# A change to a kernel

A Trainium2 kernel in raw Bass. Each change is traced through the code before it is run; then its result is given, and at the end why.

## The inputs

From the reference program:

~~~python
D_MODEL = 1024
BATCH = 1
SEQ = 512
DEPTH = 1
MOBA_HEADS = 8
MOBA_HEAD_DIM = 64
MOBA_BLOCK = 256
MOBA_TOPK = 3
MOBA_Q_CHUNK = 16
MOBA_WIDTH = MOBA_HEADS * MOBA_HEAD_DIM
DIFF_HEADS = 4
DIFF_HEAD_DIM = 64
DIFF_Q_BLOCK = 128
DIFF_WIDTH = DIFF_HEADS * 2 * DIFF_HEAD_DIM
N_BRANCHES = 2
IN_COLS = 3 * MOBA_WIDTH + 3 * DIFF_WIDTH + N_BRANCHES * D_MODEL
D_FF = -(-8 * D_MODEL // (3 * 256)) * 256
NORM_EPS = 1e-6
SUBLN_EPS = 1e-5
ALIBI_MAX_BIAS = 8.0
NEG = -1e30
CHUNK = 64
N_MEM = 256
MEM_HEADS = 4
MEM_HEAD_DIM = D_MODEL // MEM_HEADS
MIX_WIDTH = D_MODEL
HG_WIDTH = MIX_WIDTH // 2
HG_HEADS = 4
HG_HEAD_DIM = HG_WIDTH // HG_HEADS
SB_WIDTH = MIX_WIDTH - HG_WIDTH
SB_HEADS = 8
SB_HEAD_DIM = SB_WIDTH // SB_HEADS
SB_BLOCK = 128
D_FF_2 = 2816
IN_COLS_2 = 4 * HG_WIDTH + 3 * SB_WIDTH
EPS = 1e-6
_drawn_inputs = setup_inputs
def setup_inputs(seed=0):
    out = dict(first_inputs(seed))
    for name, value in second_inputs(seed + 1).items():
        if name != "x":
            out[name + "_2"] = value
    return out
def setup_inputs(seed=0):
    import zlib
    import numpy as np
    out = dict(_drawn_inputs(seed))
    spreads = {}
    factors = {'lam_q1': 8.0,
     'ffn1_norm_2': 8.0,
     'mix_norm_2': 4.5,
     'hg_gnorm_2': 8.0,
     'sb_gnorm_2': 46.897,
     'mem_q_norm_2': 8.0,
     'mem_kv_norm_2': 8.0,
     'ffn2_norm_2': 25.719}
    for name, (base, spread) in spreads.items():
        noise = np.random.default_rng([zlib.crc32(name.encode()), seed]).standard_normal(out[name].shape)
        drawn = base * np.exp(spread * noise) if base else spread * noise
        out[name] = __import__('jax').numpy.asarray(drawn.astype(out[name].dtype))
    for name, factor in factors.items():
        out[name] = (out[name] * factor).astype(out[name].dtype)
    return out
~~~

## The kernel

This version passes the check below. Parts that the changes do not touch are left out, as marked.

~~~python
import math
from contextlib import ExitStack
import numpy as np
import concourse.bass as bass
from concourse import mybir
F32 = mybir.dt.float32
F32R = mybir.dt.float32r
U32 = mybir.dt.uint32
ALU = mybir.AluOpType
ACT = mybir.ActivationFunctionType
AX = mybir.AxisListType
P = 128
T = 512
D = 1024
KD = D // P
# ... lines 16 to 18 left out
NRAW = 4
NSPL = 3
NTILE = 23
LEVELS = (64, 32, 16, 8, 4, 2, 1)
# ... lines 23 to 32 left out
PARTS = ((3, 2), (1, 0))
# ... lines 34 to 38 left out
COL, ROWS = {}, 0
for _name, _n in GAINS:
    COL[_name] = ROWS
# ... lines 42 to 51 left out
    def inc(self, name, key=None, by=1):
        n = self.count[name] = self.count.get(name, 0) + by
        if key is not None:
            self.value[name, key] = n
        return self.handle.get(name), by
    def at(self, name, key):
        return self.handle.get(name), self.value.get((name, key), 0)
# ... lines 59 to 62 left out
        self.engine, self.passed = engine, {}
    def wait_ge(self, sem, value):
        if sem is not None and self.passed.get(sem.name, 0) < value:
            self.passed[sem.name] = value
            self.engine.wait_ge(sem, value)
class Blank:
    def wait_ge(self, *a, **k):
        return self
# ... lines 71 to 74 left out
class Ring:
    def __init__(self, items):
        self.free = [(i, ()) for i in items]
        self.slot, self.after = {}, {}
    def take(self, key):
        self.slot[key], self.after[key] = self.free.pop(0)
    def give(self, key, *after):
        assert all(i != self.slot[key] for i, _ in self.free)
        self.free.append((self.slot[key], after))
# ... lines 84 to 87 left out
class Plan:
    def __init__(self, total):
        self.total = total
# ... lines 91 to 97 stand in the diff
    def dma(self):
        self.step("weight_dma", self.n_dma)
        self.n_dma += 1
    def split_to(self, n):
# ... lines 102 to 116 stand in the diff
            self.step("mm", len(self.groups) - 1, k)
        if ahead:
            self.split_to(n + cnt + NSPL)
        return [("mm", n + i) for i in range(cnt)]
    def bank(self, key):
        self.banks.take(key)
        return key
    def square(self, acc, c, src, cols, ev):
# ... lines 125 to 135 left out
    def feed(self, gen, c, gcol, free):
        key = ("n", gen)
        self.step("feed", gen, c, gcol + c, free)
        if gen in SUMMED:
# ... lines 140 to 148 left out
    def rstd(self, key, acc, ev, ones, eps, cols=T):
# ... lines 150 to 152 left out
        self.tiles.take(("R", key))
# ... lines 154 to 157 left out
    def norm(self, gen):
        if gen not in self.held:
            self.held[gen] = True
            self.rstd(("n", gen), None if gen in SUMMED else ("n", gen), ("acc_last", ("n", gen)), "onesD", 0)
        return ("n", gen)
# ... lines 163 to 174 stand in the diff
        return [self.normed(gen, p[0], b, mm, *p[3:]) for p, b, mm in zip(ps, banks, mms)]
    def turn(self, src, ev, dst, n):
        self.bank(("tb", dst))
# ... lines 178 to 182 left out
    def split_tile(self, src, ev, buf, gen, n):
        self.step("split_tile", src, ev, buf, gen, n, self.gfree if buf == "G" else self.hfree)
    def scores(self, u, i, q, k):
        slope = [DIFF_S[u - 4]] * 2 if u >= 4 else MOBA_S[2 * u:2 * u + 2]
        free = [self.held.get(("L", half), ()) for half in range(2)]
        for half in range(2):
            self.bank(("sc", (u, half), i))
        self.step("scores", u, i, slope, q, k, free)
        for half in range(2):
            self.banks.give(("sc", (u, half), i), ("lg", ((u, half), i)))
    def turn_probs(self, u, name, parts, ev, lo=LO):
        bank = self.bank(("tp", u, name))
        free = [e for _, _, PT in parts for e in self.held.get(("PT", PT), ())]
# ... lines 196 to 205 left out
        for half in range(2):
            self.tiles.take(("bias", (u, half)))
        self.scores(u, 3, q, k)
        self.scores(u, 2, q, k)
        for half in range(2):
            self.step("peak", (u, half), half, 0)
        yield
        for half in range(2):
# ... lines 214 to 219 left out
        for half in range(2):
            self.tiles.give(("bias", (u, half)), ("lg", ((u, half), 0)))
        for half in range(2):
            self.step("peak", (u, half), half, 1)
        yield "first"
        for half in range(2):
            self.step("exps", (u, half), half, 1)
        for part in range(2):
# ... lines 228 to 233 left out
        bank = ("ub", u)
# ... lines 235 to 269 left out
        self.tiles.give(("R", key), ("y", key))
# ... lines 271 to 273 left out
        def step():
            for r in sorted(running, key=lambda r: {"first": 0, None: 1, "last": 2}[r[1]]):
                r[1] = next(r[0], running)
            running[:] = [r for r in running if r[1] is not running]
# ... lines 278 to 290 left out
    def ffn(self, gen, gate, g0, up, u0, down, evac, third0):
        R = None
        for n, (f0, nf) in enumerate(THIRDS):
            G = third0 + n
            for f in range(nf):
# ... lines 296 to 299 left out
                if n == f == 0 and gen in SUMMED:
                    sums = iter(range(-1, KD))
                    def before():
# ... lines 303 to 305 left out
                    mg, mu = self.mtiles([sg, su], ("H", gen, 0), [bg, bu], before=before)
                    before()
                elif n == f == 0:
                    mg, mu = self.mtiles([sg, su], ("H", gen, 0), [bg, bu])
                else:
                    mg, = self.mtiles([sg], ("H", gen, 0), [bg])
                t, go = self.normed(gen, ("gt", key), bg, mg, 1.0, "Silu")
                R = self.norm(gen)
                self.step("gate_r", key, go, R)
                if not n == f == 0:
                    mu, = self.mtiles([su], ("H", gen, 0), [bu])
                self.step("gate_up", key, mu, bu)
                self.banks.give(bu, ("gu", key))
                self.split_tile(("gt", key), ("gu", key), "G", G, f)
                self.tiles.give(("gt", key), ("xl", ("G", G, f)))
# ... lines 321 to 327 stand in the diff
                mm, = self.mtiles([(down, f0, nf, mt * P)], ("G", G, 0), [b])
                evac(n, mt, b, mm)
            self.gfree = (mm,)
    def post_norm(self, gen, outs, acc, acc_ev, gcol, nextcol, heads):
        cols = [u * 256 + d * P for u in heads for d in range(2)]
        made = [self.memory_mtile(cols[0])]
        self.rstd(("post", gen), acc, acc_ev, "onesD", 0)
        free = self.hfree
# ... lines 336 to 343 left out
        self.tiles.give(("R", ("post", gen)), ("post", (gen, KD - 1)))
        for i, u in enumerate(heads):
            self.memory_pair(("mk", u), made[2 * i:2 * i + 2])
    def memory_mtile(self, c0, ahead=True):
        b = self.bank(("mb", c0))
        mm, = self.mtiles([("mem_w_kv_2", 0, KD, c0)], ("M", 0, 0), [b], 256, ahead=ahead)
# ... lines 350 to 352 left out
        for d, (b, mm) in enumerate(made):
            self.step("memory_pair", key, d, b, mm)
            self.banks.give(b, ("mp", (key, d)))
    def add_x(self, gen, scale, nextcol):
        free = self.hfree
        def evac(mt, b, mm, part=0, last=True):
            before = ("x", (gen, mt, part - 1)) if part else ("x", (gen - 1, mt))
            self.step("add_x", gen, mt, b, mm, scale, before, None if last else part)
            self.banks.give(b, ("x", (gen, mt)) if last else ("x", (gen, mt, part)))
            if last:
                self.feed(gen, mt, nextcol, free)
        return evac
    def half_ffn(self, gen, gu, down, nextcol, third0):
        evac = []
        def down_evac(n, mt, b, mm):
            if not evac:
# ... lines 369 to 375 stand in the diff
        rest = list(rest)
        def before():
            fn = rest.pop(0) if rest else None
            if fn is not None:
                fn()
        for first, n in GROUPS:
            banks = [self.bank(("ob", gen, mt)) for mt in range(first, first + n)]
            mms = self.mtiles([(name, 0, KD, mt * P) for mt in range(first, first + n)], ("G", G, 0), banks, before=before)
            for i, mm in enumerate(mms):
                evac(first + i, banks[i], mm)
        self.gfree = (mm,)
# ... lines 387 to 421 left out
        self.tiles.give(("R", "mem"), ("mr", 0))
    def first_block(self, turn):
# ... lines 424 to 434 left out
        mem = self.memory_in()
# ... lines 436 to 447 left out
            def project(i):
                if u == 0 and i == 2:
                    gate(*early[0])
                    return None
                if u == 0 and i == 0:
                    return self.hgroup(0, ps[0:2], lambda: next(turn, None))
                if u == 0:
                    more_consts()
                    return self.hgroup(0, ps[2:3])
                if u == 4 and i == 2:
                    more_small()
                if (ORDER.index(u), i) in MEM_AT:
                    next(mem, None)
                return self.hgroup(0, [ps[i]])
            return [lambda i=i: project(i) for i in range(3)], lambda done: self.softmax_unit(u, *done)
        self.pipeline([unit(u) for u in ORDER], [lambda g=g: gate(*g) and None for g in early[1:]])
        for _ in mem:
# ... lines 465 to 469 left out
            self.split_tile(key, ev, "H", "m", c)
            self.tiles.give(key, ("xl", ("H", "m", c)))
            ready.append(c)
        merged = []
        for mt in range(KD):
# ... lines 475 to 482 left out
                mm, = self.mtiles([(name, 0, 4, mt * P)], ("G", 0, 4 * br), [b])
# ... lines 484 to 494 left out
        self.gfree = (mm,)
        outs = []
        for first, n in GROUPS:
# ... lines 498 to 506 left out
        self.hfree = (mm,)
        self.post_norm(1, outs, "oacc1", ev, COL["norm_mix_post_g"], COL["norm_ffn_pre_g"], (0, 1))
        outs, state = [], []
        def evac(third, mt, b, mm):
            key = ("o", 2, mt)
            if third == 0:
                self.tiles.take(key)
            self.step("down", key, third, b, mm)
            ev = ("dn", (mt, third))
            self.banks.give(b, ev)
            if third == 2:
                outs.append((key, ev))
                state.append(self.square("oacc2", mt, key, T, ev))
# ... lines 520 to 522 left out
        free = [self.held.get(("L", half), ()) for half in range(2)]
# ... lines 524 to 528 left out
    def stick_unit(self, u, q, k, vr):
        self.stick_part(u, 0, q, k)
        v = self.turn(*vr, ("tv", u), 4)
        yield
        self.step("stick_exp", u, 0)
# ... lines 534 to 551 stand in the diff
        self.tiles.give(v[0], mm)
        ev = self.square(key, 0, bank, T, mm)
# ... lines 554 to 558 left out
    def prepare(self, u, n, q, f):
# ... lines 560 to 599 left out
        kt = self.turn(("kd", u), ("kd", u), ("kt", u), 3)
# ... lines 601 to 608 left out
        bank = self.bank(("gub", u))
        mm = ("go", u)
# ... lines 611 to 622 left out
        self.tiles.give(g, ("og", u))
# ... lines 624 to 626 left out
        free = self.held.get(("L", u % 2), ())
# ... lines 628 to 651 left out
    def second_block(self):
        self.half_ffn(2, "ffn1_w_gu_2", "ffn1_w_down_2", COL["mix_norm_2"], 4)
        self.out_gate = [None] * 4
# ... lines 655 to 672 stand in the diff
                self.mem_v[u] = (("mv", u), ("mp", (("mv", u), 1)))
# ... lines 674 to 680 stand in the diff
            def project(d):
                if u < 3 and d == 1:
                    turned(u)
                if u == 3 and d == 0:
                    half(3, 0)
                return self.hgroup(4, [(("mqr", u, d), "mem_w_q_2", u * 256 + d * P, 0.0625)])
            return [lambda d=d: project(d) for d in range(2)], lambda done: self.memory_unit(u, *done)
        step = self.pipeline([memory(u) for u in range(4)], [lambda: half(3, 1)], True)
# ... lines 689 to 727 stand in the diff
    def run(self):
        self.step("first_consts")
        self.tiles.take("gain0")
        self.bank("gain0")
        self.step("gain0")
        self.tiles.give("gain0", ("g0", 0))
# ... lines 734 to 743 left out
        turn = self.turns()
        for _ in range(EARLY):
            next(turn)
# ... lines 747 to 752 stand in the diff
    def tile(self, key):
        return self.mem["TS"][:, self.plan.tiles.slot[key], :]
    def bank(self, key):
        return self.mem["PS"][self.plan.banks.slot[key]]
# ... lines 757 to 764 left out
    def tile_free(self, key):
        return self.plan.tiles.after[key]
    def bank_free(self, key):
        return self.plan.banks.after[key]
    def x_hi(self, xs, k, cols):
# ... lines 770 to 775 stand in the diff
    return slice(PO[j], PO[j] + P * (4 - j))
def turned(m, bk, parts):
# ... lines 778 to 785 left out
    i, half = b
    c, n = {3: (SLO[3], T), 2: (SLO[0], T), 1: (SLO[1], 256)}[i]
    return m["L"][half][:, c:c + n - cut], bk[:, 0:n - cut]
def tensor_program(e, sg, plan, m):
    g, at = Gate(e), Homes(plan, m)
    ident = m["ident"]
    def wait_all(events):
        for ev in events:
            g.wait_ge(*sg.at(*ev))
    def gain0():
        bk = at.bank("gain0")
        g.wait_ge(*sg.at("ident", 0))
        g.wait_ge(*sg.at("d_first", 0))
        e.transpose(bk[:, 0:KD], at.tile("gain0")[0:KD, 0:P], ident[0:KD, 0:KD]).then_inc(*sg.inc("g0", 0))
# ... lines 800 to 808 left out
        bk, f = at.bank(("tx", c)), (c % 2) * P
# ... lines 810 to 815 left out
    def memory_turn(c):
        v = at.tile(("ml", c)).rearrange("p (i f) -> p i f", i=2)
        bk = at.bank(("mt", c))
        g.wait_ge(*sg.at(f"d_mem{c}", c))
        wait_all(at.bank_free(("mt", c)))
        for a in range(2):
            for j in range(2):
# ... lines 823 to 834 stand in the diff
            g.wait_ge(*sg.at("xh", (xs[0], xs[1], xs[2] + k)))
            e.matmul(bk, wh, xh, start=k == 0, stop=False)
            g.wait_ge(*sg.at("lo", n + i))
            e.matmul(bk, wl, xh, start=False, stop=False)
# ... lines 839 to 845 stand in the diff
        if c == 0:
            wait_all(at.bank_free(("stat", key)))
        e.matmul(at.bank(("stat", key)), m["onesD"], at.tile((key, c)), start=c == 0, stop=c == KD - 1).then_inc(
            *(sg.inc("ssq", (key, c)) if c < KD - 1 else sg.inc("stat", key)))
    def rstd(key, acc, ev, ones, eps, cols):
        if acc is None:
            return
        bk = at.bank(("stat", key))
        g.wait_ge(*sg.at(*(("ones", 0) if ones == "onesD" else ("const", 0))))
# ... lines 855 to 857 left out
    def turn(src, ev, dst, n):
        bk, t = at.bank(("tb", dst)), at.tile(src)
# ... lines 860 to 868 left out
        for half in range(2):
# ... lines 870 to 874 left out
        bk, c = at.bank(("tp", u, name)), 0
        g.wait_ge(*sg.at(*ev))
        wait_all(at.bank_free(("tp", u, name)))
        for half, j, _ in parts:
# ... lines 879 to 913 left out
        H, E, bk = LEVELS[n], at.tile(("E", u, n)), at.bank(("lv", u, n))
# ... lines 915 to 923 left out
        bk, F, Q = at.bank(("dg", u)), at.tile(f[0]), at.tile(q[0])
# ... lines 925 to 932 left out
        bk, K, V = at.bank(("kv", u)), at.tile(kt[0]), at.tile(v[0])
# ... lines 934 to 941 left out
        bk, V, St, B, At = at.bank(("gub", u)), at.tile(v[0]), at.tile(("St", u)), at.tile(("B", u)), m["AT"][:, u % 2, :]
# ... lines 943 to 953 left out
        bk, kv = at.bank(("ms", u, p)), at.tile(("mk", u))
# ... lines 955 to 964 left out
    def memory_probs(u, j, free):
        bk, L = at.bank(("mj", u, j)), m["L"][u % 2]
# ... lines 967 to 971 left out
    def memory_values(u, d, v):
        bk, V, PT = at.bank(("mo", 2 * u + d)), at.tile(v[0]), m["PT"][u % 2]
        g.wait_ge(*sg.at(*v[1]))
        wait_all(at.bank_free(("mo", 2 * u + d)))
        for j in range(2):
            g.wait_ge(*sg.at("mq", (u, j)))
# ... lines 978 to 1006 stand in the diff
def scalar_program(e, sg, plan, m):
    g, at = Gate(e), Homes(plan, m)
    G, S, X = m["G"], m["SM"], m["X"]
    tables = []
    def wait_all(events):
        for ev in events:
            g.wait_ge(*sg.at(*ev))
    def explog():
# ... lines 1015 to 1026 stand in the diff
        wait_all(free)
        e.activation(m["HH"][:, c, :], X[:, c, :], ACT.Copy, scale=G[:, gcol:gcol + 1]).then_inc(*sg.inc("xh", ("H", gen, c)))
    def square(acc, home, src, cols, ev):
        g.wait_ge(*sg.at(*ev))
        wait_all(at.tile_free(home))
        e.activation(at.tile(home)[:, 0:cols], at.view(src)[:, 0:cols], ACT.Square).then_inc(*sg.inc("sq", home))
    def rstd(key, acc, ev, ones, eps, cols):
        bk, r = at.bank(("stat", key))[:, 0:cols], at.tile(("R", key))[:, 0:cols]
        explog()
        g.wait_ge(*sg.at("stat", key))
        g.wait_ge(*sg.at("ones", 0))
        wait_all(at.tile_free(("R", key)))
# ... lines 1039 to 1050 stand in the diff
        e.activation(at.tile(key), at.bank(bank), ACT.Copy).then_inc(*sg.inc("pl", key))
    def turn(src, ev, dst, n):
        g.wait_ge(*sg.at("tn", dst))
        wait_all(at.tile_free(dst))
        e.activation(at.tile(dst)[:, 0:n * P], at.bank(("tb", dst))[:, 0:n * P], ACT.Copy).then_inc(*sg.inc("td", dst))
    def split_tile(src, ev, buf, gen, n, free):
# ... lines 1057 to 1073 left out
        st, L = m["ST"][:, half, :], m["L"][half]
# ... lines 1075 to 1105 left out
        e.activation(v, v, ACT.Exp, scale=-1.0).then_inc(*sg.inc("sw", (u, part)))
# ... lines 1107 to 1111 left out
    def prepare(u, n, q, f):
        E = at.tile(("E", u, n))
# ... lines 1114 to 1116 left out
    def k_decay(u, f):
        E = at.tile(("kd", u))
# ... lines 1119 to 1131 left out
    def memory_scores(u, p, q0, q1, free, tot):
        L, st, bk = m["L"][u % 2], m["ST"][:, u % 2, :], at.bank(("ms", u, p))
# ... lines 1134 to 1136 left out
        for a in range(2):
            i = 2 * p + a
            o = e.activation(L[:, i * 256:(i + 1) * 256], bk[:, a * 256:(a + 1) * 256], ACT.Exp,
                             bias=st[:, 4 + i:5 + i], accum_out=st[:, 8 + i:9 + i])
        o.then_inc(*sg.inc("me", (u, p)))
    def memory_probs(u, j, free):
# ... lines 1143 to 1167 stand in the diff
        if i:
            y = m["O"][h][:, i, a * T:(a + 1) * T]
# ... lines 1170 to 1180 stand in the diff
def vector_program(e, sg, plan, m):
    g, at = Gate(e), Homes(plan, m)
    G, S, X = m["G"], m["SM"], m["X"]
    def wait_all(events):
        for ev in events:
            g.wait_ge(*sg.at(*ev))
    def gain0():
        g.wait_ge(*sg.at("g0", 0))
        e.tensor_copy(G[:, 0:KD], at.bank("gain0")[:, 0:KD]).then_inc(*sg.inc("gain", 0))
# ... lines 1190 to 1192 left out
    def small_terms():
# ... lines 1194 to 1216 left out
        e.reduce_sum(S[:, 25:26], lam[:, 2, :], axis=AX.X).then_inc(*sg.inc("lam", 0))
        g.wait_ge(*sg.at("st_b", 1))
        e.tensor_tensor(S[:, 28:29], S[:, 27:28], S[:, 26:27], ALU.subtract).then_inc(*sg.inc("st_v"))
        g.wait_ge(*sg.last("st_v"))
        e.tensor_scalar(S[:, 29:30], S[:, 28:29], -LAM_INIT, None, ALU.add).then_inc(*sg.inc("small", 0))
    def consts(i):
        if i == 2:
            g.wait_ge(*sg.at("ident", 0))
# ... lines 1225 to 1234 stand in the diff
        e.tensor_copy(X[:, c, :], at.bank(("tx", c))).then_inc(*sg.inc("x", (0, c)))
    def feed(gen, c, gcol, free):
        g.wait_ge(*sg.at("xh", ("H", gen, c)))
        g.wait_ge(*sg.at("x", (gen, c)))
        e.scalar_tensor_tensor(m["HL"][:, c, :], X[:, c, :], G[:, gcol:gcol + 1], m["HH"][:, c, :].bitcast(F32),
                               ALU.mult, ALU.subtract).then_inc(*sg.inc("xl", ("H", gen, c)))
    def square_last(acc, c, cols):
# ... lines 1242 to 1244 left out
        e.tensor_tensor(a, a, s, ALU.add).then_inc(*sg.inc("acc_last", acc))
    def rstd(key, acc, ev, ones, eps, cols):
        bk, R, a = at.bank(("stat", key))[:, 0:cols], at.tile(("R", key))[:, 0:cols], at.tile(("Ra", key))[:, 0:cols]
        g.wait_ge(*sg.at("rs", key))
        wait_all(at.tile_free(("Ra", key)))
        e.scalar_tensor_tensor(a, R, 4.0, R, ALU.mult, ALU.mult).then_inc(*sg.inc("rv"))
        g.wait_ge(*sg.last("rv"))
# ... lines 1252 to 1258 stand in the diff
        e.scalar_tensor_tensor(at.tile(key), at.bank(bank), scale, at.tile(("R", R)), ALU.mult, ALU.mult).then_inc(*sg.inc("pj", key))
    def split_tile(src, ev, buf, gen, n, free):
        g.wait_ge(*sg.at("xh", (buf, gen, n)))
        g.wait_ge(*sg.at(*ev))
        wait_all(free)
        e.tensor_tensor(m[buf + "L"][:, n, :], at.view(src), m[buf + "H"][:, n, :].bitcast(F32), ALU.subtract).then_inc(
# ... lines 1265 to 1282 left out
        for half in range(2):
# ... lines 1284 to 1287 left out
            e.tensor_tensor_reduce(out=m["L"][half][:, rows_of(i)], in0=at.bank(("sc", key, i))[:, 0:n],
                                   in1=at.tile(("bias", key))[:, 384 - i * P:T], scale=1.0, scalar=-3.0e38,
                                   op0=ALU.add, op1=ALU.max, accum_out=m["ST"][:, half, i:i + 1]).then_inc(*sg.inc("lg", (key, i)))
# ... lines 1291 to 1295 left out
        st, L, c = m["ST"][:, half, :], m["L"][half], PARTS[part][-1]
# ... lines 1297 to 1304 left out
        st, L, c = m["ST"][:, half, :], m["L"], PARTS[part][-1]
# ... lines 1306 to 1344 left out
        t, mt = at.tile(key), key[2]
# ... lines 1346 to 1356 left out
        e.scalar_tensor_tensor(y, y, G[:, gcol:gcol + 1], at.tile(("R", ("post", gen))), ALU.mult, ALU.mult).then_inc(
            *sg.inc("post", (gen, c)))
# ... lines 1359 to 1389 left out
    def prepare(u, n, q, f):
        H = LEVELS[n]
        E, K, Q = (blocks(at.tile(x), 2 * H) for x in (("E", u, n), f[0], q[0]))
# ... lines 1393 to 1398 left out
        H = LEVELS[n]
# ... lines 1400 to 1408 left out
    def k_decay(u, f):
        E = at.tile(("kd", u))
# ... lines 1411 to 1423 left out
        bk, St, tot = at.bank(("kv", u)), at.tile(("St", u)), m["ST"][:, u % 2, 0:4]
# ... lines 1425 to 1432 left out
    def out_gate(u, gate, gev):
        y = at.tile(("y", ("g", u)))
        g.wait_ge(*sg.at("y", ("g", u)))
        g.wait_ge(*sg.at(*gev))
        e.tensor_tensor(y, y, at.tile(gate), ALU.mult).then_inc(*sg.inc("og", u))
    def memory_scores(u, p, q0, q1, free, tot):
        st, bk = m["ST"][:, u % 2, :], at.bank(("ms", u, p))
# ... lines 1440 to 1444 left out
    def memory_scaled(u):
        L, st = m["L"][u % 2], m["ST"][:, u % 2, :]
# ... lines 1447 to 1452 left out
        o.then_inc(*sg.inc("mn", u))
    def add_half(key, b, mm):
# ... lines 1455 to 1475 stand in the diff
        if i == 0:
            y = m["O"][h][:, 0, a * T:(a + 1) * T]
            g.wait_ge(*sg.at("fR", h))
            g.wait_ge(*sg.at("oc", (h, KD - 1)))
            e.tensor_scalar(y, y, m["ST"][:, h, 0:1], None, ALU.mult).then_inc(*sg.inc("ov", (h, a)))
    todo = dict(gain0=gain0, gain1=gain1, small_terms=small_terms, consts=consts, split=split, turn_x=turn_x, feed=feed,
                square_last=square_last, rstd=rstd, normed=normed, split_tile=split_tile, memory_lo=memory_lo, memory_r=memory_r,
                memory_pair=memory_pair, scores=scores, peak=peak, scaled=scaled, combine=combine, turn_probs=turn_probs,
# ... lines 1484 to 1490 stand in the diff
def pool_program(e, sg, plan, m):
    g, at = Gate(e), Homes(plan, m)
    def wait_all(events):
        for ev in events:
            g.wait_ge(*sg.at(*ev))
    def fill(ap, value):
        e.memset(ap, value).then_inc(*sg.inc("fill"))
        g.wait_ge(*sg.last("fill"))
# ... lines 1499 to 1558 left out
        e.tensor_tensor(t, t, at.tile(("R", R)), ALU.mult).then_inc(*sg.inc("gr", key))
    def prepare(u, n, q, f):
        H = LEVELS[n]
        B, E = blocks(at.tile(("B", u)), 2 * H), blocks(at.tile(("E", u, n)), 2 * H)
        edge = B[:, :, H - 1:H].to_broadcast([P, T // (2 * H), H])
        g.wait_ge(*sg.at("dB", u))
        wait_all(at.tile_free(("E", u, n)))
        e.tensor_tensor(E[:, :, 0:H], edge, B[:, :, 0:H], ALU.subtract)
        e.tensor_tensor(E[:, :, H:2 * H], B[:, :, H:2 * H], edge, ALU.subtract).then_inc(*sg.inc("eb", (u, n)))
    def k_decay(u, f):
        B, E = blocks(at.tile(("B", u)), P), blocks(at.tile(("kd", u)), P)
# ... lines 1570 to 1583 stand in the diff
def sync_program(e, sg, plan, m, dram, out):
    g, at = Gate(e), Homes(plan, m)
# ... lines 1586 to 1588 left out
    def wait_all(events):
        for ev in events:
            g.wait_ge(*sg.at(*ev))
# ... lines 1592 to 1594 left out
    def gain0():
        e.dma_start(at.tile("gain0")[0:KD, 0:P], rows("norm_mix_pre_g")).then_inc(*sg.inc("d_first", 0, 16))
    def load_x(c):
# ... lines 1598 to 1602 left out
    def small_loads():
        t = at.tile("small")
        wait_all(at.tile_free("small"))
        for i, (name, n) in enumerate(GAINS[1:]):
            a = COL[name] - KD
            e.dma_start(t[a:a + n, 0:P], rows("hg_lb_raw_2" if name == "lb" else name)).then_inc(*sg.inc(f"d_gain{i}", i, 16))
        lam = t[:, P:P + 256].rearrange("p (k f) -> p k f", k=4)
# ... lines 1610 to 1616 stand in the diff
        e.dma_start(m["RAW"][:, n % NRAW, 0:kt, :], src).then_inc(*sg.inc(f"d_raw{n % NRAW}", n, 16))
    def memory_load(c):
# ... lines 1619 to 1629 stand in the diff
    for h in range(2):
        for i in range(2):
# ... lines 1632 to 1637 left out
        mem = {}
        mem["RAW"] = sb("RAW", [P, NRAW, KD, P])
        mem["WH"] = sb("WH", [P, NSPL, KD, P], F32R)
        mem["WL"] = sb("WL", [P, NSPL, KD, P], F32R)
# ... lines 1642 to 1646 left out
        mem["X"] = sb("X", [P, KD, T])
# ... lines 1648 to 1661 left out
        mem["G"] = sb("G", [P, 128])
        mem["eps"] = sb("eps", [P, 2])
# ... lines 1664 to 1714 left out
~~~

## The check

Each version is built for the chip and then run in the instruction-level simulator with its race detector on. The run must end, and the outputs must be finite and agree with the reference within bounds. A version can fail by a data race, a semaphore race, a deadlock, NaN or inf, wrong values, a read of memory that it has not written, or a refusal by the build. The simulator fills memory that was never written with NaN and refuses most reads of bytes that still belong to an earlier tile. The race detector takes semaphore waits and drains, with what follows from them, as order. Queue order serves between TensorE's matmuls and transposes, except in the row-tile case below; on another engine it does not order a compute instruction's write after an earlier compute instruction's read, whatever the distance. It also counts as data races, when nothing orders them, two engines on one PSUM bank and 32-partition quadrant, reads included; two matmuls from different row tiles of one tiling mode into one bank and quadrant; and two Pool instructions in which different Q7 cores both read or both write the same 16 partitions, the cores being counted from each operand's start partition. A wait on an engine's compute instruction covers its earlier compute instructions. Most reads of SBUF or PSUM bytes last written under another tensor's name are refused, padding included.

## Change 1, to the kernel above

~~~diff
--- before.py
+++ after.py
@@ -91,7 +91,7 @@
         self.steps, self.weights, self.groups = [], [], []
         self.tiles, self.banks = Ring(range(NTILE)), Ring(range(8))
         self.n_dma = self.n_split = 0
-        self.held, self.hfree, self.gfree = {}, (), ()
+        self.held, self.hfree, self.gfree, self.due = {}, (), (), []
         self.run()
     def step(self, *a):
         self.steps.append(a)
@@ -102,15 +102,15 @@
         while self.n_split < min(self.total, n):
             while self.n_dma < min(self.total, self.n_split + NRAW):
                 self.dma()
-            self.step("split", self.n_split)
+            self.step("split", self.n_split, self.hfree)
             self.n_split += 1
             if self.n_dma < self.total:
                 self.dma()
-    def mtiles(self, specs, xs, banks, cols=T, ahead=True, before=None, col0=0):
+    def mtiles(self, specs, xs, banks, cols=T, ahead=True, before=None):
         n, cnt, kt = len(self.weights), len(specs), specs[0][2]
         self.weights += specs
         self.split_to(n + NSPL)
-        self.groups.append((n, cnt, xs, banks, cols, kt, col0))
+        self.groups.append((n, cnt, xs, banks, slice(0, cols), kt))
         for k in range(kt):
             if before:
                 before()
@@ -163,12 +163,20 @@
     def end_norm(self, gen, *after):
         self.hfree = (("mm", len(self.weights) - 1),)
         self.tiles.give(("R", ("n", gen)), *after)
-    def normed(self, gen, key, bank, mm, scale=1.0, func=None):
+    def normed(self, gen, key, bank, mm, scale=1.0, func=None, later=False):
         R = self.norm(gen)
         self.tiles.take(key)
-        self.step("normed", key, bank, mm, scale, func, R)
+        self.step("normed", key, bank, mm, scale, R)
         self.banks.give(bank, ("pj", key))
+        if func and later:
+            self.due.append((key, func))
+        elif func:
+            self.step("func", key, func)
         return key, ("fn", key) if func else ("pj", key)
+    def due_funcs(self):
+        for a in self.due:
+            self.step("func", *a)
+        self.due = []
     def hgroup(self, gen, ps, before=None):
         banks = [self.bank(("pb", key)) for key, *_ in ps]
         mms = self.mtiles([(name, 0, KD, c0) for _, name, c0, *_ in ps], ("H", gen, 0), banks, ahead=len(ps) > 1, before=before)
@@ -321,7 +329,7 @@
             if n == 2:
                 self.end_norm(gen, ("pj", ("gt", (G, nf - 1))), ("gr", (G, nf - 1)))
             if n == 2 and gen == 5:
-                self.last_down(down, f0, nf, G)
+                self.last_down(down, f0, nf, G, evac)
                 return
             for mt in range(KD):
                 b = self.bank(("db", G, mt))
@@ -369,7 +377,7 @@
                 evac.append(self.add_x(gen + 1, 0.5, nextcol))
             if n == 2 and mt == 0:
                 evac[0] = self.add_x(gen + 1, 0.5, nextcol)
-            evac[0](mt, b, mm, n, n == 2)
+            evac[0](mt, b, mm, n, n == 2 and nextcol is not None)
         self.ffn(gen, gu, 0, gu, FF, down, down_evac, third0)
     def out_proj(self, gen, name, G, nextcol, rest):
         evac = self.add_x(gen, 1.0, nextcol)
@@ -534,18 +542,20 @@
         self.stick_part(u, 1, q, k)
         self.tiles.give(q[0], ("sk", (u, STICK[1][-1])))
         self.tiles.give(k[0], ("sk", (u, STICK[1][-1])))
-        yield
-        yield
+        if u == 3:
+            yield
+        yield "last"
         self.step("stick_exp", u, 1)
-        yield
+        yield "first"
         key, ev = ("t", u), ("sw", (u, 1))
         a = self.turn_probs(key, "a", [(0, 0, 0)], ev, SLO)
         b = self.turn_probs(key, "b", [(0, 1, 0), (0, 3, 0)], ev, SLO)
+        yield "first"
         c = self.turn_probs(key, "c", [(1, 0, 1)], ev, SLO)
         d = self.turn_probs(key, "d", [(1, 1, 1), (1, 3, 1)], ev, SLO)
         e = self.turn_probs(key, "e", [(0, 2, 0), (1, 2, 1)], ev, SLO)
         self.held["L", 0] = self.held["L", 1] = (("tp", (key, "e")),)
-        yield
+        yield "first"
         bank, mm = self.bank(("tub", u)), ("vl", (key, 1))
         self.values(key, [(0, slice(0, 64), ("PT", 0)), (1, slice(64, P), ("PT", 1))], v, bank, [[a, b, e, b], [c, d, e, d]])
         self.held["PT", 0] = self.held["PT", 1] = (mm,)
@@ -655,18 +665,20 @@
         self.mem_v = [None] * 4
         made = {}
         def project(key, c0, *how):
+            self.due_funcs()
             return self.hgroup(3, [(key, "w_in_2", c0, *how)])
         def out_gate(u):
-            self.out_gate[u], = project(("og", u), 1536 + u * P, 1.0, "Silu")
+            self.out_gate[u], = project(("og", u), 1536 + u * P, 1.0, "Silu", True)
         def gated(u):
             c = u * P
-            return ([lambda: project(("gq", u), c), lambda: project(("gf", u), 512 + c, 1.0, "Sigmoid"),
+            return ([lambda: project(("gq", u), c), lambda: project(("gf", u), 512 + c, 1.0, "Sigmoid", True),
                      lambda: project(("gi", u), 1024 + c)], lambda done: self.gated_unit(u, *done))
         def stick(u):
             c = u * P
             return ([lambda: out_gate(u)] * (u < 3) + [lambda: project(("tq", u), 2048 + c, 0.125), lambda: project(("tk", u), 2560 + c),
                                                        lambda: project(("ti", u), 3072 + c)], lambda done: self.stick_unit(u, *done))
         def half(u, d):
+            self.due_funcs()
             made[u, d] = self.memory_mtile(D + u * 256 + d * P)
             if d:
                 self.memory_pair(("mv", u), [made[u, 0], made[u, 1]])
@@ -674,7 +686,7 @@
         def turned(u):
             self.mem_v[u] = self.turn(*self.mem_v[u], ("mvt", u), 4)
         step = self.pipeline([f(u) for u in range(4) for f in (gated, stick)],
-                             [lambda: out_gate(3)] + [lambda u=u, d=d: half(u, d) for u in range(3) for d in range(2)], True)
+                             [lambda: half(0, 0), lambda: out_gate(3)] + [lambda u=u, d=d: half(u, d) for u, d in HALVES], True)
         self.end_norm(3, ("pj", ("og", 3)))
         self.out_proj(4, "w_out_2", 7, COL["mem_q_norm_2"], [step])
         def memory(u):
@@ -689,39 +701,42 @@
         self.end_norm(4, ("pj", ("mqr", 3, 1)))
         self.out_proj(5, "mem_w_o_2", 8, COL["ffn2_norm_2"], [step, None, lambda: turned(3), None, step])
         self.half_ffn(5, "ffn2_w_gu_2", "ffn2_w_down_2", None, 9)
-    def last_down(self, down, f0, nf, G):
+    def last_down(self, down, f0, nf, G, evac):
+        for a in range(2):
+            self.tiles.take(("grow", a))
+            self.tiles.take(("sj", a))
+        self.step("gain_rows")
+        for mt in range(KD):
+            b = self.bank(("db", G, mt))
+            mm, = self.mtiles([(down, f0, 2, mt * P)], ("G", G, 0), [b])
+            if mt == 0:
+                n = len(self.weights) - 1 + KD
+            evac(2, mt, b, mm)
         for h in range(2):
             for mt in range(KD):
                 key = (h, mt)
                 b = self.bank(("lb", key))
-                mm, = self.mtiles([(down, f0, nf, mt * P)], ("G", G, 0), [b], 256, col0=256 * h)
-                if h and mt == 0:
-                    self.finish(0)
-                self.step("add_half", key, b, mm)
+                if h == 0:
+                    self.weights.append((down, f0 + 2, nf - 2, mt * P, mt))
+                    self.split_to(len(self.weights) + NSPL)
+                self.groups.append((n + mt, 1, ("G", G, 2), [b], slice(256 * h, 256 * h + 256), nf - 2))
+                for k in range(nf - 2):
+                    self.step("mm", len(self.groups) - 1, k)
+                self.step("add_half", key, b, ("mm", n + mt if h == 0 else ("h", n + mt)))
                 self.banks.give(b, ("xo", key))
                 if mt:
                     self.turn_half((h, mt - 1))
-                self.tiles.take(("fg", key))
-                self.step("final_gain", key)
-                self.tiles.take(("so", key))
-                self.step("square_half", key)
-                if 0 < mt < KD - 1:
-                    self.step("square_half_add", key)
-                    self.tiles.give(("so", key), ("ao", key))
+                elif h:
+                    self.turn_half((0, KD - 1))
+                    self.finish(0)
+        self.turn_half((1, KD - 1))
         self.finish(1)
     def turn_half(self, key):
         self.bank(("to", key))
         self.step("turn_half", key, self.held["L", 0] + self.held["L", 1] + self.held["PT", 0] + self.held["PT", 1])
-        self.tiles.give(("fg", key), ("to", key))
-        self.banks.give(("to", key), ("oc", key))
+        self.banks.give(("to", key), ("oc", key), ("os", key))
     def finish(self, h):
-        self.bank(("fin", h))
         self.step("finish", h)
-        self.tiles.give(("so", (h, 0)), ("fin", h))
-        self.tiles.give(("so", (h, KD - 1)), ("fin", h))
-        self.turn_half((h, KD - 1))
-        self.step("finish_r", h)
-        self.banks.give(("fin", h), ("fR", h))
         for i in range(2):
             for a in range(2):
                 self.step("store", h, i, a)
@@ -747,6 +762,7 @@
         self.first_block(turn)
         self.second_block()
 ORDER = (0, 4, 5, 6, 7, 1, 2, 3)
+HALVES = ((0, 1), (1, 0), (1, 1), (2, 0), (2, 1))
 class Homes:
     def __init__(self, plan, mem):
         self.plan, self.mem = plan, mem
@@ -770,6 +786,11 @@
         return self.mem[xs[0] + "H"][:, xs[2] + k, cols]
     def x_lo(self, xs, k, cols):
         return self.mem[xs[0] + "L"][:, xs[2] + k, cols]
+    def weight(self, n, part):
+        _, _, kt, _, *home = self.plan.weights[n]
+        if home:
+            return self.mem["H" + part][:, home[0], 0:kt * P].rearrange("p (k f) -> p k f", f=P)
+        return self.mem["W" + part][:, n % NSPL, 0:kt, :]
 def blocks(ap, h):
     return ap.rearrange("p (m h) -> p m h", h=h)
 def pieces(j):
@@ -823,12 +844,11 @@
                 i = e.transpose(bk[:, (2 * a + j) * P:(2 * a + j + 1) * P], v[:, j, a * P:(a + 1) * P], ident)
         i.then_inc(*sg.inc("mt", c))
     def mm(gid, k):
-        n, cnt, xs, banks, cols, kt, col0 = plan.groups[gid]
-        xh, xl = at.x_hi(xs, k, slice(col0, col0 + cols)), at.x_lo(xs, k, slice(col0, col0 + cols))
+        n, cnt, xs, banks, cols, kt = plan.groups[gid]
+        xh, xl = at.x_hi(xs, k, cols), at.x_lo(xs, k, cols)
         for i in range(cnt):
-            s = (n + i) % NSPL
-            bk = at.bank(banks[i])[:, 0:cols]
-            wh, wl = m["WH"][:, s, k, :], m["WL"][:, s, k, :]
+            bk = at.bank(banks[i])[:, 0:cols.stop - cols.start]
+            wh, wl = at.weight(n + i, "H")[:, k, :], at.weight(n + i, "L")[:, k, :]
             if k == 0:
                 wait_all(at.bank_free(banks[i]))
             g.wait_ge(*sg.at("hi", n + i))
@@ -839,7 +859,7 @@
             g.wait_ge(*sg.at("xl", (xs[0], xs[1], xs[2] + k)))
             last = e.matmul(bk, wh, xl, start=False, stop=k == kt - 1)
             if k == kt - 1:
-                last.then_inc(*sg.inc("mm", n + i))
+                last.then_inc(*sg.inc("mm", ("h", n + i) if cols.start else n + i))
     def sum_square(key, c):
         g.wait_ge(*sg.at("ones", 0))
         g.wait_ge(*sg.at("sq", (key, c)))
@@ -978,29 +998,18 @@
             o = e.matmul(bk, V[:, (2 * d + j) * P:(2 * d + j + 1) * P], PT[:, j * T:(j + 1) * T], start=j == 0, stop=j == 1)
         o.then_inc(*sg.inc("mo", 2 * u + d))
     def turn_half(key, free):
-        bk, t = at.bank(("to", key)), at.tile(("fg", key))
-        g.wait_ge(*sg.at("fg", key))
+        h, mt = key
+        bk = at.bank(("to", key))
+        g.wait_ge(*sg.at("xo", key))
         wait_all(at.bank_free(("to", key)))
-        for j in range(2):
-            i = e.transpose(bk[:, j * P:(j + 1) * P], t[:, j * P:(j + 1) * P], ident)
-        i.then_inc(*sg.inc("to", key))
-    def finish(h):
-        bk = at.bank(("fin", h))
-        g.wait_ge(*sg.at("ao", (h, KD - 2)))
-        wait_all(at.bank_free(("fin", h)))
-        for c in (0, KD - 1):
-            t = at.tile(("so", (h, c)))
-            if c:
-                g.wait_ge(*sg.at("so", (h, c)))
-            for j in range(2):
-                o = e.matmul(bk[:, j:j + 1], t[:, j * P:(j + 1) * P], m["onesD"][:, 0:1], start=c == j == 0, stop=c > 0,
-                             skip_group_check=True)
-        o.then_inc(*sg.inc("fin", h))
+        for i in range(2):
+            o = e.transpose(bk[:, i * P:(i + 1) * P], m["X"][:, mt, (2 * h + i) * P:(2 * h + i + 1) * P], ident)
+        o.then_inc(*sg.inc("to", key))
     todo = dict(gain0=gain0, gain1=gain1, turn_x=turn_x, memory_turn=memory_turn, mm=mm, sum_square=sum_square,
                 rstd=rstd, turn=turn, scores=scores,
                 turn_probs=turn_probs, values=values, stick_part=stick_part, level=level,
                 diagonal=diagonal, state=state, gated_out=gated_out, memory_scores=memory_scores, memory_probs=memory_probs,
-                memory_values=memory_values, turn_half=turn_half, finish=finish)
+                memory_values=memory_values, turn_half=turn_half)
     for kind, *a in plan.steps:
         if kind in todo:
             todo[kind](*a)
@@ -1015,12 +1024,14 @@
         if not tables:
             tables.append(EXPLOG)
             load_tables(e, EXPLOG)
-    def split(n):
-        kt, s = plan.weights[n][2], n % NSPL
+    def split(n, free):
+        kt = plan.weights[n][2]
         g.wait_ge(*sg.at(f"d_raw{n % NRAW}", n))
-        if n >= NSPL:
+        if len(plan.weights[n]) > 4:
+            wait_all(free)
+        elif n >= NSPL:
             g.wait_ge(*sg.at("mm", n - NSPL))
-        e.activation(m["WH"][:, s, 0:kt, :], m["RAW"][:, n % NRAW, 0:kt, :], ACT.Copy).then_inc(*sg.inc("hi", n))
+        e.activation(at.weight(n, "H"), m["RAW"][:, n % NRAW, 0:kt, :], ACT.Copy).then_inc(*sg.inc("hi", n))
     def feed(gen, c, gcol, free):
         g.wait_ge(*sg.at("x", (gen, c)))
         g.wait_ge(*sg.at("gain", 0 if gen == 0 else 1))
@@ -1039,12 +1050,11 @@
         e.activation(r, bk, ACT.Ln, bias=m["eps"][:, eps:eps + 1], scale=4.0).then_inc(*sg.inc("rs"))
         g.wait_ge(*sg.last("rs"))
         e.activation(r, r, ACT.Exp, scale=-0.5).then_inc(*sg.inc("rs", key))
-    def normed(key, bank, mm, scale, func, R):
-        if func is not None:
-            tables.clear()
-            t = at.tile(key)
-            g.wait_ge(*sg.at("pj", key))
-            e.activation(t, t, ACT.Silu if func == "Silu" else ACT.Sigmoid).then_inc(*sg.inc("fn", key))
+    def func(key, name):
+        tables.clear()
+        t = at.tile(key)
+        g.wait_ge(*sg.at("pj", key))
+        e.activation(t, t, ACT.Silu if name == "Silu" else ACT.Sigmoid).then_inc(*sg.inc("fn", key))
     def plain(key, bank, mm):
         g.wait_ge(*sg.at(*mm))
         wait_all(at.tile_free(key))
@@ -1143,25 +1153,22 @@
         g.wait_ge(*sg.at("mj", (u, j)))
         wait_all(free)
         e.activation(m["PT"][u % 2][:, j * T:(j + 1) * T], at.bank(("mj", u, j)), ACT.Copy).then_inc(*sg.inc("mq", (u, j)))
-    def final_gain(key):
+    def turn_half(key, free):
+        h, mt = key
         if key == (0, 0):
             explog()
-    def square_half(key):
-        h, mt = key
-        g.wait_ge(*sg.at("xo", key))
-        wait_all(at.tile_free(("so", key)))
-        e.activation(at.tile(("so", key))[:, 0:256], X[:, mt, 256 * h:256 * h + 256], ACT.Square).then_inc(*sg.inc("so", key))
-    def turn_half(key, free):
-        h, mt = key
         g.wait_ge(*sg.at("to", key))
-        wait_all(free)
-        e.activation(m["O"][h][:, :, mt * P:(mt + 1) * P], blocks(at.bank(("to", key))[:, 0:256], P),
-                     ACT.Copy).then_inc(*sg.inc("oc", key))
+        wait_all(at.tile_free(("sj", 0)))
+        for i in range(2):
+            c = 16 * h + 8 * i + mt
+            o = e.activation(at.tile(("sj", i))[:, 0:P], at.bank(("to", key))[:, i * P:(i + 1) * P], ACT.Square, scale=1 / 32,
+                             accum_out=S[:, c:c + 1])
+        o.then_inc(*sg.inc("os", key))
     def finish(h):
-        r, bk = m["ST"][:, h, 0:2], at.bank(("fin", h))
+        r = m["ST"][:, h, 0:2]
         explog()
-        g.wait_ge(*sg.at("fin", h))
-        e.activation(r, bk[:, 0:2], ACT.Ln, bias=m["eps"][:, 0:1], scale=4.0).then_inc(*sg.inc("fr"))
+        g.wait_ge(*sg.at("ms_", h))
+        e.activation(r, m["ST"][:, h, 4:6], ACT.Ln, bias=m["eps"][:, 0:1], scale=4.0).then_inc(*sg.inc("fr"))
         g.wait_ge(*sg.last("fr"))
         e.activation(r, r, ACT.Exp, scale=-0.5).then_inc(*sg.inc("fr", h))
     def store(h, i, a):
@@ -1170,11 +1177,10 @@
             g.wait_ge(*sg.at("fR", h))
             g.wait_ge(*sg.at("oc", (h, KD - 1)))
             e.activation(y, y, ACT.Copy, scale=m["ST"][:, h, i:i + 1]).then_inc(*sg.inc("oa", (h, a)))
-    todo = dict(split=split, feed=feed, square=square, rstd=rstd, normed=normed, plain=plain, turn=turn, split_tile=split_tile,
+    todo = dict(split=split, feed=feed, square=square, rstd=rstd, func=func, plain=plain, turn=turn, split_tile=split_tile,
                 memory_hi=memory_hi, small_terms=small_terms, exps=exps, turn_probs=turn_probs, stick_part=stick_part,
                 stick_exp=stick_exp, decay=decay, prepare=prepare, k_decay=k_decay, q_decay=q_decay,
-                memory_scores=memory_scores, memory_probs=memory_probs, final_gain=final_gain, square_half=square_half,
-                turn_half=turn_half, finish=finish, store=store)
+                memory_scores=memory_scores, memory_probs=memory_probs, turn_half=turn_half, finish=finish, store=store)
     for kind, *a in plan.steps:
         if kind in todo:
             todo[kind](*a)
@@ -1225,10 +1231,12 @@
             e.tensor_copy(m["identr"], m["ident"])
             g.wait_ge(*sg.at("upper", 0))
             e.tensor_copy(m["negmask"], m["AT"][:, 0, 0:P]).then_inc(*sg.inc("mask", 0))
-    def split(n):
-        kt, s = plan.weights[n][2], n % NSPL
+    def split(n, free):
+        kt = plan.weights[n][2]
         g.wait_ge(*sg.at("hi", n))
-        e.tensor_tensor(m["WL"][:, s, 0:kt, :], m["RAW"][:, n % NRAW, 0:kt, :], m["WH"][:, s, 0:kt, :].bitcast(F32),
+        if len(plan.weights[n]) > 4:
+            wait_all(free)
+        e.tensor_tensor(at.weight(n, "L"), m["RAW"][:, n % NRAW, 0:kt, :], at.weight(n, "H").bitcast(F32),
                         ALU.subtract).then_inc(*sg.inc("lo", n))
     def turn_x(c):
         g.wait_ge(*sg.at("tx", c))
@@ -1252,7 +1260,7 @@
         e.scalar_tensor_tensor(a, bk, 1e-5 if eps else 1e-6, a, ALU.add, ALU.mult).then_inc(*sg.inc("rb", key))
         g.wait_ge(*sg.last("rb"))
         e.scalar_tensor_tensor(R, a, 3.0, R, ALU.subtract, ALU.mult, reverse0=True).then_inc(*sg.inc("R", key))
-    def normed(key, bank, mm, scale, func, R):
+    def normed(key, bank, mm, scale, R):
         g.wait_ge(*sg.at(*mm))
         g.wait_ge(*sg.at("R", R))
         wait_all(at.tile_free(key))
@@ -1455,21 +1463,24 @@
         h, mt = key
         x = X[:, mt, 256 * h:256 * h + 256]
         g.wait_ge(*sg.at(*mm))
-        g.wait_ge(*sg.at("x", (6, mt, 1)))
+        g.wait_ge(*sg.at("x", (6, mt, 2)))
         e.scalar_tensor_tensor(x, at.bank(b)[:, 0:256], 0.5, x, ALU.mult, ALU.add).then_inc(*sg.inc("xo", key))
-    def final_gain(key):
+    def turn_half(key, free):
         h, mt = key
-        i = COL["final_norm_2"] + mt
-        g.wait_ge(*sg.at("xo", key))
-        wait_all(at.tile_free(("fg", key)))
-        e.tensor_scalar(at.tile(("fg", key))[:, 0:256], X[:, mt, 256 * h:256 * h + 256], G[:, i:i + 1], None, ALU.mult).then_inc(
-            *sg.inc("fg", key))
-    def finish_r(h):
-        R, a, bk = m["ST"][:, h, 0:2], m["ST"][:, h, 4:6], at.bank(("fin", h))
+        row = at.tile(("grow", mt // 4))[:, mt % 4 * P:(mt % 4 + 1) * P]
+        g.wait_ge(*sg.at("to", key))
+        g.wait_ge(*sg.at("d_grow", 0))
+        wait_all(free)
+        e.tensor_tensor(m["O"][h][:, :, mt * P:(mt + 1) * P], blocks(at.bank(("to", key))[:, 0:256], P),
+                        row.unsqueeze(1).to_broadcast([P, 2, P]), ALU.mult).then_inc(*sg.inc("oc", key))
+    def finish(h):
+        R, mean, a = m["ST"][:, h, 0:2], m["ST"][:, h, 4:6], m["ST"][:, h, 8:10]
+        g.wait_ge(*sg.at("os", (h, KD - 1)))
+        e.reduce_sum(mean, S[:, 16 * h:16 * h + 16].rearrange("p (i c) -> p i c", c=KD), axis=AX.X).then_inc(*sg.inc("ms_", h))
         g.wait_ge(*sg.at("fr", h))
         e.scalar_tensor_tensor(a, R, 4.0, R, ALU.mult, ALU.mult).then_inc(*sg.inc("fv"))
         g.wait_ge(*sg.last("fv"))
-        e.scalar_tensor_tensor(a, bk[:, 0:2], 1e-6, a, ALU.add, ALU.mult).then_inc(*sg.inc("fv"))
+        e.scalar_tensor_tensor(a, mean, 1e-6, a, ALU.add, ALU.mult).then_inc(*sg.inc("fv"))
         g.wait_ge(*sg.last("fv"))
         e.scalar_tensor_tensor(R, a, 3.0, R, ALU.subtract, ALU.mult, reverse0=True).then_inc(*sg.inc("fR", h))
     def store(h, i, a):
@@ -1484,7 +1495,7 @@
                 head_norm=head_norm, branch=branch, merge_last=merge_last, gate_up=gate_up, down=down, post=post, add_x=add_x,
                 stick_part=stick_part, decay=decay, prepare=prepare, level=level, k_decay=k_decay,
                 diagonal=diagonal, q_decay=q_decay, state=state, out_gate=out_gate, memory_scores=memory_scores,
-                memory_scaled=memory_scaled, add_half=add_half, final_gain=final_gain, finish_r=finish_r, store=store)
+                memory_scaled=memory_scaled, add_half=add_half, turn_half=turn_half, finish=finish, store=store)
     for kind, *a in plan.steps:
         if kind in todo:
             todo[kind](*a)
@@ -1570,14 +1581,8 @@
         g.wait_ge(*sg.at("dB", u))
         wait_all(at.tile_free(("kd", u)))
         e.tensor_tensor(E, B[:, :, P - 1:P].to_broadcast([P, 4, P]), B, ALU.subtract).then_inc(*sg.inc("eb", (u, 7)))
-    def square_half_add(key):
-        h, mt = key
-        a, s = at.tile(("so", (h, 0)))[:, 0:256], at.tile(("so", key))[:, 0:256]
-        g.wait_ge(*sg.at("so", key))
-        g.wait_ge(*(sg.at("so", (h, 0)) if mt == 1 else sg.at("ao", (h, mt - 1))))
-        e.tensor_tensor(a, a, s, ALU.add).then_inc(*sg.inc("ao", key))
     todo = dict(first_consts=first_consts, consts=consts, square_add=square_add, scores=scores, merge=merge, gate_r=gate_r,
-                prepare=prepare, k_decay=k_decay, square_half_add=square_half_add)
+                prepare=prepare, k_decay=k_decay)
     for kind, *a in plan.steps:
         if kind in todo:
             todo[kind](*a)
@@ -1610,7 +1615,7 @@
         for k, name in enumerate(("lam_q1", "lam_k1", "lam_q2", "lam_k2")):
             e.dma_start(lam[:, k, :], dram[name][0, :].partition_broadcast(P)).then_inc(*sg.inc(f"d_lam{k}", k, 16))
     def weight_dma(n):
-        name, k0, kt, c0 = plan.weights[n]
+        name, k0, kt, c0 = plan.weights[n][:4]
         src = dram[name].rearrange("(c p) n -> p c n", p=P)[:, k0:k0 + kt, c0:c0 + P]
         if n >= NRAW:
             g.wait_ge(*sg.at("lo", n - NRAW))
@@ -1619,11 +1624,17 @@
         v = at.tile(("ml", c)).rearrange("p (i f) -> p i f", i=2)
         wait_all(at.tile_free(("ml", c)))
         e.dma_start(v, md[:, :, c * P:(c + 2) * P]).then_inc(*sg.inc(f"d_mem{c}", c, 16))
+    def gain_rows():
+        for a in range(2):
+            wait_all(at.tile_free(("grow", a)))
+        for a in range(2):
+            e.dma_start(at.tile(("grow", a)), dram["final_norm_2"][a * T:(a + 1) * T].partition_broadcast(P)).then_inc(
+                *sg.inc("d_grow", 0, 16))
     def store(h, i, a):
         c = slice(a * T, (a + 1) * T)
         g.wait_ge(*sg.at("oa" if i else "ov", (h, a)))
         e.dma_start(od[:, 2 * h + i, c], m["O"][h][:, i, c]).then_inc(*sg.inc(f"d_out{h}{i}{a}", 0, 16))
-    todo = dict(gain0=gain0, load_x=load_x, small_loads=small_loads, weight_dma=weight_dma, memory_load=memory_load, store=store)
+    todo = dict(gain0=gain0, load_x=load_x, small_loads=small_loads, weight_dma=weight_dma, memory_load=memory_load, gain_rows=gain_rows, store=store)
     for kind, *a in plan.steps:
         if kind in todo:
             todo[kind](*a)
~~~

### Trace

1. Hunks in order.
- `Plan.__init__`: adds the list `due`.
- `split_to`/`mtiles`: the `split` step carries `hfree`; groups hold a column slice; `col0` goes.
- `normed`/`due_funcs`: the activation becomes its own `func` step, optionally delayed (sems `pj`, `fn`).
- `ffn`, `half_ffn`: `last_down` receives `evac`; part 2 of gen 6 is not "last" (`("x",(6,mt,2))`).
- `stick_unit`: yields re-marked.
- `second_block`: `due_funcs` before each projection; Silu and Sigmoid delayed; tail list reordered with `HALVES`.
- `last_down`, `turn_half`, `finish`: tiles `grow`, `sj`; banks `db`, `lb`, `to`; home weights in HH/HL; bank `to` freed after `oc` and `os`.
- `Homes.weight`: home view `HH[:, mt, 0:kt*P]`.
- Tensor `mm`: key `("h", n+i)` for the second half; `turn_half` transposes X; `finish` removed.
- Scalar: `split` waits on `free`; `func`; `turn_half` squares the bank with `accum_out=S[:, c]`; `finish` waits on `ms_`.
- Vector: `split`; `add_half`; `turn_half` multiplies the bank by `grow` into O; `finish` reduces S.
- Pool: `square_half_add` removed.
- Sync: `[:4]`; `gain_rows` with `d_grow`.

2. Bank `("to", key)`: who touches it, and in what order?
- TensorE writes `bk[:, i*P:(i+1)*P]` for i = 0, 1 and ends with `o.then_inc(*sg.inc("to", key))`.
- ScalarE `turn_half` waits `sg.at("to", key)` and `tile_free(("sj", 0))`. It then reads `at.bank(("to", key))[:, i*P:(i+1)*P]` with `ACT.Square`, on all 128 partitions, and increments `os`.
- VectorE `turn_half` waits `sg.at("to", key)`, `sg.at("d_grow", 0)` and `wait_all(free)`. It reads `blocks(at.bank(("to", key))[:, 0:256], P)` on all 128 partitions and increments `oc`.
- Before the change only ScalarE read this bank. Now two engines read columns 0:256.
- Does either reader wait for the other on the same key? ScalarE never waits on `oc` inside `turn_half`, and VectorE never waits on `os` there. `free` holds the events of `held["L"]` and `held["PT"]`, which date from the attention units. `tile_free(("sj",0))` holds events of that tile's earlier owner.

3. Could an indirect chain order them? First trip, key (0,0), stepped at h=0, mt=1 after `add_half (0,1)`.
- Vector order: `add_half(0,0)`, `add_half(0,1)`, `turn_half(0,0)`, with `split` steps interleaved. Scalar order: `split` steps, `explog()`, `turn_half(0,0)`.
- A Vector `split` waits on `hi` from ScalarE. That orders a later Vector instruction after an earlier scalar one only if a split falls after the scalar `turn_half` and before the vector `turn_half` of the same key. Both come from one `self.step("turn_half", ...)`, so every split lies before both or after both.
- A scalar `split` of a home weight waits on `hfree` and `d_raw`. `d_raw` follows `lo` of n−4, a Vector instruction that precedes the step in question for any split placed before it.
- So anything ScalarE knows at `turn_half(0,0)` precedes Vector's `turn_half(0,0)`, and the reverse holds too.
- Middle trip (0,4) and last trip (1,7) have the same shape. The wait on `("os",(h,7))` sits in Vector `finish`, after Vector's `turn_half((h,7))`. The wait on `("oc",(h,7))` sits in scalar `store`, after the squares.
- `self.banks.give(("to", key), ("oc", key), ("os", key))` guards only the next writer of the bank.
- The Trainium skill's page "PSUM — Partial Sum Buffer" states that two different engines on one bank and quadrant collide, a ScalarE read against a VectorE read included. The check counts that as a data race. All 16 keys carry an unordered pair.

4. Weight indices in `last_down`. Let W be `len(weights)` at entry. The first `mtiles` appends weight W, so `n = W + 8`. The eight two-chunk weights take W..W+7, and the home weights take W+8..W+15, matching `n + mt`.
- h=0 has `cols.start == 0`, key `n+mt`; h=1 has start 256, key `("h", n+mt)`. `add_half` waits on the matching key.
- Ring slots `n % NSPL` are not used for home weights, and no ring weight follows them, so no ring guard is lost.
- `split_to` runs ahead of the append; scalar and vector programs read `plan.weights[n]` after planning, so the five-field form is seen.

5. Home weights overwrite HH/HL. A home split can be stepped at the earliest by the look-ahead `n + cnt + NSPL` inside the `db` loop, after `end_norm(gen, ...)` has set `hfree` to the last matmul on H. Both `split` programs do `wait_all(free)` for such weights. Gen 6 no longer reaches `feed`, since `last` is false, so nothing else writes H. The view needs `(nf-2)*128 <= 512` if a row of HH has T columns; `THIRDS` and the shape of HH are left out. Matmuls wait on `hi` and `lo` of `n+i`, which closes the read side.

6. X chain. `evac(2, mt, ...)` waits `("x",(6,mt,1))` and, by `banks.give`, publishes `("x",(6,mt,2))`; `add_half` now waits on that key. The body of Vector `add_x` is left out. The transposes of X wait on `xo` of the same key. For (0,0) they read columns 0:256, while `add_half(1,0)` writes 256:512, so these are disjoint.

7. `d_grow`. Two DMAs increment it by 16 under one key; `self.value[name, key] = n` is overwritten, so the wait value is 32. Only both completions reach 32, so this is sound. Whether new names such as `d_grow`, `os`, `ms_` get handles automatically is decided in lines left out.

8. Neighbours on ScalarE. `sj` tiles 0 and 1 are rewritten for each key with no wait on the earlier `os` directly, and only `tile_free(("sj", 0))` is waited, not `("sj", 1)`. A write to `("sj", 1)` may therefore be unordered against its earlier owner, unless the `to` wait covers it. `S[:, 0:32]` was read by earlier code (columns 24 to 29 hold the lambda terms); those reads are far upstream of `to` through Vector's `xo`. The `sj` case is a possible second race of the same class, in the same step.

9. Values in `finish`. Squares with `scale=1/32` sum to x²/1024 per chunk; c = 16h + 8i + mt covers 0..31; the reduce over `c=KD` gives the mean per token, as the `onesD` matmul did. Waits run `os` → `ms_` → `fr` → `fv` → `fR` with no cycle. `store` waits on `fR` and on `oc (h,7)`, now from VectorE.

10. Delayed `func`. `gf` is flushed by the next `project(("gi", u))` before `gated_unit` starts; `og` for u<3 by `project(("tq", u))`; `og 3` by `half(0, 1)`, the next tail item. Consumers wait on `("fn", key)`. The pipeline body and the effect of the new yields in `stick_unit` are left out, so an earlier fault there cannot be shown from the printed lines.

11. Weighing. The unordered ScalarE and VectorE reads of bank `("to", key)` exist on every schedule, from key (0,0) onward, because no wait or chain of waits links them. The `sj` write is a possible fault of the same class. Semaphore counts, indices and values close. The rescheduled pipeline could in principle fail earlier, but nothing printed indicates that. The forecast is a data race, a PSUM bank conflict in `turn_half`.

Verdict before the run: it fails with a data race (chance of passing: 3 in 100).

### Result

The version failed with a data race.

~~~text
PsumBankConflict: PSUM bank conflict (core 0): DVE READ(ps6) and the earlier Activation READ(ps6) both use PSUM bank 6, partitions 0-31, and nothing orders them: the earlier instruction is Activation instruction #978 and engine DVE is only synchronized with Activation instructions through #977.
Prior Instruction I-12757 : ACT Activation wait:S[s_xl]>=134 out=[dt.float32@TS_set+6144:[[11776, 128], [1, 128]], dt.float32@SM_set:[[32, 128], [1, 1]]] in=[dt.float32@ps6_set:[[512, 128], [1, 128]], 0, 0.03125, 0] func=ActivationFunctionType.Square 
Current Instruction I-16026 : DVE TensorTensor wait:S[s_mj]>=8 out=[dt.float32@L_set:[[2560, 128], [1280, 2], [1, 128]]] in=[dt.float32@ps6_set:[[512, 128], [1, 256]], dt.float32@TS_set+4608:[[11776, 128], [0, 2], [1, 128]]] op=AluOpType.mult  update:S[s_oc]++1
~~~

## Trying a fix

Steps 2 and 3 found it: DVE's I-16026 reads ps6 against the square I-12757, Activation #978, with DVE synchronized only through #977. VectorE must wait for `os`, whose producer needs nothing later from VectorE. Step 8's `sj` guards and rewrites are closed too.

~~~diff
--- before.py
+++ after.py
@@ -1160,4 +1160,7 @@
         g.wait_ge(*sg.at("to", key))
         wait_all(at.tile_free(("sj", 0)))
+        wait_all(at.tile_free(("sj", 1)))
+        if key != (0, 0):
+            g.wait_ge(*sg.last("os"))
         for i in range(2):
             c = 16 * h + 8 * i + mt
@@ -1470,4 +1473,5 @@
         row = at.tile(("grow", mt // 4))[:, mt % 4 * P:(mt % 4 + 1) * P]
         g.wait_ge(*sg.at("to", key))
+        g.wait_ge(*sg.at("os", key))
         g.wait_ge(*sg.at("d_grow", 0))
         wait_all(free)
~~~

`os` rises on the second square, so its wait puts both ScalarE reads before VectorE's read for all 16 keys. The squares need only `to` and earlier events, so no cycle appears. The wait on the last `os` orders the rewrites of both `sj` tiles. The run stopped at key (0, 0), so later faults in the home weights, `finish` or the stores may have been hidden, but the printed waits there close. Chance of passing: 85 in 100.

The patched version passed the check.

The pass confirms that the `os` wait in VectorE's `turn_half` puts the two readers in order; the patched version was not run on a chip. This cures the fault and gives up the overlap of squares and multiply on one key. By the printed waits, a ScalarE wait on `oc` of the same key in its place would order the two readers too; that was not run. The added `sj` guard and the wait on the last `os` were not tested alone, so neither is proven needed.

## Why change 1 failed

The rule is in the check and in the Trainium skill's "PSUM — Partial Sum Buffer": two engines on one bank and quadrant collide, read against read included. Before the change ScalarE's Copy was the sole reader of this bank, so `to` was guard enough. On a chip the skill reports `PSUM_COLLISION` and mostly wrong data for colliding readers.

The trace in hindsight. The forecast before the change was right: steps 2 and 3 decide the case, and both hold.

Steps 5, 6, 7 and 10 rested partly on left-out lines. The patched version keeps the home view, the `(6,mt,2)` key, the new semaphore names and the rescheduled pipeline, and it passed, which settles those doubts for the check. Step 5's "no longer" is wrong: before the change `ffn` returned from the third part of gen 5 without calling `evac`, so gen 6 reached `feed` in neither version. Its conclusion is unaffected.

The possible second fault of step 8, the `sj` writes, was never reported. The patched version guards both tiles and makes each key's squares wait for the previous `os`. Whether those writes would have failed with the `os` wait in VectorE alone was not run.

To carry over. When a change adds a second engine reading a PSUM bank in the same 32-partition quadrant, check that a wait, direct or through a chain of waits, puts one reader after the other; a shared wait on the TensorE producer, or listing both readers as the bank's release, does not order them.
